# A change to a kernel

A Trainium2 kernel in raw Bass. Each change is traced through the code before it is run; then its result is given, and at the end why.

## The inputs

From the reference program:

~~~python
D_MODEL = 2048
BATCH = 1
SEQ = 256
DEPTH = 2
HEAD_DIM = 128
MIX_WIDTH = 2048
Q_BLOCK = 128
ROPE_THETA = 10000.0
EPS = 1e-6
MASKED = -1e30
FORCED = 1e9
NSA_HEADS = 8
NSA_KV_GROUPS = 2
NSA_CMP_LEN = 32
NSA_CMP_STRIDE = 16
NSA_CMP_HIDDEN = 256
NSA_SEL_LEN = 64
NSA_SEL_TOPN = 16
NSA_WINDOW = 512
DIFF_HEADS = 4
DIFF_QK_DIM = 64
DIFF_V_DIM = 128
DSA_HEADS = 12
DSA_KV_HEADS = 4
IDX_HEADS = 16
IDX_DIM = 64
DSA_TOPK_MAX = 256
MEM_HEADS = 4
MEM_LEN = 256
EVEN_SPLITS = (
    NSA_HEADS * HEAD_DIM,
    6 * NSA_KV_GROUPS * HEAD_DIM,
    NSA_HEADS * 3,
    NSA_HEADS * HEAD_DIM,
    DIFF_HEADS * 2 * DIFF_QK_DIM,
    DIFF_HEADS * 2 * DIFF_QK_DIM,
    DIFF_HEADS * DIFF_V_DIM,
    DIFF_HEADS * DIFF_V_DIM,
    MEM_HEADS * HEAD_DIM,
    MEM_HEADS * HEAD_DIM,
)
EVEN_IN = sum(EVEN_SPLITS)
ODD_IN = sum(ODD_SPLITS)
DEPTH_2 = 1
POOL_WIDTH = 1024
POOL_WINDOWS = (2, 4, 8, 16)
POOL_GROUPS = len(POOL_WINDOWS)
POOL_GROUP = POOL_WIDTH // POOL_GROUPS
def setup_inputs(seed=0):
    out = dict(first_inputs(seed))
    for name, value in second_inputs(seed + 1).items():
        if name != "x":
            out[name + "_2"] = value
    return out
def setup_inputs(seed=0):
    import zlib
    import numpy as np
    out = dict(_drawn_inputs(seed))
    spreads = {}
    factors = {'norm_gain': 3.049,
     'mem_norm_gain': 8.0,
     'mem_qk_gain': 8.0,
     'nsa_qk_gain': 8.0,
     'diff_qk_gain': 5.539,
     'diff_lambda': 7.103,
     'diff_subln_gain': 6.381,
     'dsa_qk_gain': 8.0,
     'g_mix_2': 4.806,
     'g_cross_2': 8.0,
     'g_mem_2': 8.0,
     'g_ffn_2': 64.0,
     'g_final_2': 7.839}
    for name, (base, spread) in spreads.items():
        noise = np.random.default_rng([zlib.crc32(name.encode()), seed]).standard_normal(out[name].shape)
        drawn = base * np.exp(spread * noise) if base else spread * noise
        out[name] = __import__('jax').numpy.asarray(drawn.astype(out[name].dtype))
    for name, factor in factors.items():
        out[name] = (out[name] * factor).astype(out[name].dtype)
    return out
~~~

## The kernel

This version passes the check below. Parts that the changes do not touch are left out, as marked.

~~~python
import math
from contextlib import ExitStack
import concourse.bass as bass
from concourse import mybir
import numpy as np
F32 = mybir.dt.float32
F32R = mybir.dt.float32r
BF16 = mybir.dt.bfloat16
I32 = mybir.dt.int32
U32 = mybir.dt.uint32
ALU = mybir.AluOpType
ACT = mybir.ActivationFunctionType
AX = mybir.AxisListType.X
P = 128
D = 2048
S = 256
NT = S // P
KC = D // P
# ... lines 19 to 22 left out
RAW = 4
COLS = 512
STEP_GZ, STEP_CI = 352, 368
N_CMP, CMP_STRIDE, CMP_LEN, CMP_HID = 15, 16, 32, 256
# ... lines 27 to 75 left out
def build_in(nc, A, out, ctx):
    def sb(name, shape, dt=F32):
        return ctx.enter_context(nc.sbuf_tensor(name, shape, dt))
    def sem(name):
        return ctx.enter_context(nc.semaphore(name))
    ps = ctx.enter_context(nc.psum_tensor("ps", [P, 8, 512], F32))
    sb("to_2048", [P, 480])
    x = sb("x", [P, NT, D])
    hT = sb("hT", [P, KC, 2, S], F32R)
    hT_hi, hT_lo = hT[:, :, 0], hT[:, :, 1]
    raw = sb("raw", [P, RAW, 2048])
    w_hi = sb("w_hi", [P, 2, 2048], F32R)
    w_lo = sb("w_lo", [P, 2, 2048], F32R)
# ... lines 89 to 96 left out
    gains = sb("gains", [P, 7, KC])
    small = sb("small", [P, 256])
    def W(off, *shape):
        n = int(np.prod(shape))
        assert off + n <= WORK, (off, shape)
        v = work[:, off:off + n]
        if len(shape) == 2:
            v = v.rearrange("p (a b) -> p a b", a=shape[0])
        elif len(shape) == 3:
            v = v.rearrange("p (a b c) -> p a b c", a=shape[0], b=shape[1])
        return v
# ... lines 108 to 110 left out
    item_used = sem("item_used")
# ... lines 112 to 137 left out
    o_used = sem("o_used")
    rel_ready = sem("rel_ready")
    relu_done = sem("relu_done")
    rel_used = sem("rel_used")
    const_in = sem("const_in")
    mem_in = sem("mem_in")
    mem_half = sem("mem_half")
    late_in = sem("late_in")
    bank_done = sem("bank_done")
    quarter_sq = sem("quarter_sq")
# ... lines 148 to 153 stand in the diff
    x_in = sem("x_in")
    fin_in = sem("fin_in")
    fin_sum = sem("fin_sum")
    fin_var = sem("fin_var")
    fin_sd = sem("fin_sd")
    dve_out = sem("dve_out")
    mix_hi = sem("mix_hi")
    mix_ready = sem("mix_ready")
    mix_lo = sem("mix_lo")
    gelu_done = sem("gelu_done")
# ... lines 164 to 187 left out
    class Gemm:
        def __init__(self, w, c0, c1, dst, step=COLS, order=(0, 1, 2, 3)):
# ... lines 190 to 195 left out
            for c in range(c0, c1, step):
# ... lines 197 to 199 left out
                for j in order if c == c0 else range(4):
                    at = 4 * KC // 4 * P * c + j * P * 4 * n
                    items.append(Item(w[at:at + P * 4 * n].rearrange("(p x) -> p x", p=P), (4, n)))
    class OutGemm:
        def __init__(self, w, parts, columns):
# ... lines 205 to 208 left out
            for j, c, _, _ in self.steps[0] + self.steps[1]:
                at = 4 * KC // 4 * P * COLS * c + j * P * 4 * COLS
# ... lines 211 to 280 left out
    QTR = 32
    PARTS = E1 // QTR
# ... lines 283 to 287 left out
    u_first = [n_static + QTR * order.index(("U", q)) for q in range(PARTS)]
    v_first = [n_static + QTR * order.index(("V", q)) for q in range(PARTS)]
    HALVED, HLOOPS = PARTS - 2, QTR // RAW // 2
    c_first = [QTR * (q + (q > HALVED)) for q in range(PARTS)]
    turn_counts = [(0, 0)]
    class Turn:
        def __init__(self, blocks, split=False, dve_only=False):
            self.first, self.blocks, self.split = len(turn_counts) - 1, blocks, split
            for b, (_, outs) in enumerate(blocks):
# ... lines 297 to 300 left out
                elif (self.first + b) % 2 == 0 and not dve_only:
# ... lines 302 to 311 left out
    def row_turn(src, gain, quarters=(0, 1, 2, 3), shift=0):
        blocks = []
        for k in [4 * q + e for q in quarters for e in (0, 2)]:
            blocks.append(([src[:, t, (k + i - shift) * P:(k + i - shift + 1) * P] for i in range(2) for t in range(NT)],
                           [(hT_hi[:, k + i], hT_lo[:, k + i], (i * S, (i + 1) * S),
# ... lines 317 to 442 left out
    CTS = [W(QTR * S * q, QTR, S) for q in range(2)]
    E1T = W(19936, S)
    E2T = W(20192, S)
    GT = W(20448, S)
    IOTA = W(20704, P)
    def WB(off, *shape):
        return W(off, int(np.prod(shape)) // 2).bitcast(BF16)
    hot_r = WB(16384, 2, TG, P).rearrange("p (b t r) -> p b t r", b=2, t=TG)
    hot_e = WB(17408, 2, TG, QTR).rearrange("p (b t e) -> p b t e", b=2, t=TG)
    hot_g = WB(17664, 2, 3, TG, QTR).rearrange("p (b n t e) -> p b n t e", b=2, n=3, t=TG)
# ... lines 453 to 458 stand in the diff
    V16 = W(12288, NT, 16, 16)
    I16F = W(12800, NT, 16, 16)
    CAND = W(13312, 8, 256)
    SC16 = W(15360, NT, 8, 16)
    CI16F = W(15616, NT, 8, 16)
    OTHER = 18432
    PICK = W(8192, 8, 256)
    KEYS = W(16128, NT, 3, P)
    SKN = W(16896, 2, P)
    MXK = W(16896, NT, 8)
# ... lines 469 to 484 left out
    def _(sp):
# ... lines 486 to 503 left out
        for n, (what, q) in enumerate(order):
            base, src = n_static + QTR * n, uu if what == "U" else vv
            if (what, q) == ("V", HALVED):
                for k in range(2):
                    with sp.Fori(0, HLOOPS) as i:
                        for s in range(RAW):
                            sp.wait_ge(lo_done, 4 * i + (base + 16 * k + s - RAW + 1))
                            rows = src[bass.ds(8 * i + (q * QTR + 2 * s), 2)][:, :, 1024 * (1 - k):1024 * (2 - k)]
# ... lines 512 to 514 left out
            with sp.Fori(0, QTR // RAW) as i:
                for s in range(RAW):
                    sp.wait_ge(lo_done, 4 * i + (base + s - RAW + 1))
                    sp.dma_start(raw[:, s], src[bass.ds(4 * i + (q * QTR + s), 1)].rearrange("a p c -> p (a c)")
# ... lines 519 to 533 left out
    class Steps:
# ... lines 535 to 546 left out
        def arrive(self):
            self.phase += 1
            self.eng.drain().then_inc(over, 1)
        def wait_all(self):
            self.eng.wait_ge(over, 3 * self.phase)
        def begin(self, g):
            self.slot, self.base = -1, g if isinstance(g, int) else 4 * g.first
# ... lines 554 to 560 left out
        def pair_at(self, slot):
            self.pairs += 1
            self.eng.drain().then_inc(both, 1)
            yield from self.until(slot)
            self.eng.wait_ge(both, 2 * self.pairs)
        def pair(self):
            self.pairs += 1
            self.eng.drain().then_inc(both, 1)
            self.eng.wait_ge(both, 2 * self.pairs)
        def hand(self):
            self.eng.drain().then_inc(handed, 1)
# ... lines 572 to 583 left out
    def _(pe):
# ... lines 585 to 608 left out
        def gemm(g, side=None, turned=None, turning=None):
            n_full = sum(w == g.step for w in g.widths)
            def group(i, q, width, turned=None, turning=None, order=(0, 1, 2, 3)):
                par = (g.first + q) % 2
                for j in range(4):
# ... lines 614 to 617 left out
                    for k in range(4):
                        c = 4 * order[j] + k
                        for t in range(NT):
                            o = ps[:, 2 * par + t, 0:width]
                            hi, lo = hT_hi[:, c, t * P:(t + 1) * P], hT_lo[:, c, t * P:(t + 1) * P]
                            wh = w_hi[:, j % 2, k * width:(k + 1) * width]
                            wl = w_lo[:, j % 2, k * width:(k + 1) * width]
                            pe.matmul(o, hi, wh, start=(j + k == 0), stop=False)
                            pe.matmul(o, hi, wl, start=False, stop=False)
                            mm = pe.matmul(o, lo, wh, start=False, stop=(j == 3 and k == 3))
                    mm.then_inc(item_used, 1)
# ... lines 629 to 634 left out
            def emptied(i):
                if not isinstance(i, int) or g.dve0 + i - 1 > 0:
# ... lines 637 to 640 left out
            if pairs:
# ... lines 642 to 647 left out
                with pe.Fori(first, pairs) as r:
# ... lines 649 to 655 left out
        def out_part(g, p, rows=None, ahead=0, turning=None, side=None):
# ... lines 657 to 660 left out
            for m, (j, c, begins, ends) in enumerate(steps):
# ... lines 662 to 670 left out
                for k in range(4):
                    for t in range(NT):
                        o = ps[:, 2 * ((g.first + n_sum) % 2) + t, :]
                        hi, lo = hT_hi[:, 4 * j + k, t * P:(t + 1) * P], hT_lo[:, 4 * j + k, t * P:(t + 1) * P]
                        wh, wl = w_hi[:, n % 2, k * COLS:(k + 1) * COLS], w_lo[:, n % 2, k * COLS:(k + 1) * COLS]
                        pe.matmul(o, hi, wh, start=begins and k == 0, stop=False)
                        pe.matmul(o, hi, wl, start=False, stop=False)
                        mm = pe.matmul(o, lo, wh, start=False, stop=ends and k == 3)
                mm.then_inc(item_used, 1)
# ... lines 680 to 703 left out
        def scores(n):
# ... lines 705 to 708 left out
            for i in range(2):
                o = ps[:, u["bank"], i * w:(i + 1) * w]
                if u["mask"] is not None:
                    pe.matmul(o, identb[:], u["mask"][:, u["tile"], 0:w], start=(i == 0), stop=False,
                              skip_group_check=True)
                    mm = pe.matmul(o, u["q"][i], u["k"][i][:, 0:w], start=False, stop=True, skip_group_check=True)
                else:
                    mm = pe.matmul(o, u["q"][i], u["k"][i][:, 0:w], start=(i == 0), stop=True,
                                   skip_group_check=True)
# ... lines 718 to 788 left out
        def cmp_gemm(side):
            for j in range(2):
                pe.wait_ge(evac_act, cmp_act0 - 1 + j)
                pe.wait_ge(evac_dve, cmp_dve0 - 1 + j)
                for q in range(4):
# ... lines 794 to 796 left out
                    for l in range(8):
                        o = ps[0:32, 2 * ((cmp_first + j) % 2), 0:CMP_HID]
                        hi, lo = c_hi[:, q % 2, l * 32:l * 32 + 32], c_lo[:, q % 2, l * 32:l * 32 + 32]
                        wh = w_hi[:, n % 2, l * CMP_HID:(l + 1) * CMP_HID]
                        wl = w_lo[:, n % 2, l * CMP_HID:(l + 1) * CMP_HID]
                        first, last = q + l == 0, q == 3 and l == 7
                        pe.matmul(o, hi, wh, start=first, stop=False)
                        pe.matmul(o, hi, wl, start=False, stop=False)
                        mm = pe.matmul(o, lo, wh, start=False, stop=last)
                    mm.then_inc(item_used, 1)
                    st.side(side, n)
        def first_side():
# ... lines 809 to 826 left out
            for j in range(2):
                for g in range(2):
                    for c in range(2):
                        mm = pe.matmul(ps[0:N_CMP, 7, (2 * j + g) * P:(2 * j + g + 1) * P],
                                       CHT[:, j, c, g * 16:g * 16 + N_CMP], W2[:, j, c], start=(c == 0), stop=(c == 1),
                                       skip_group_check=True)
# ... lines 833 to 841 left out
        def compressed(r):
            if r == 0:
                for t in range(NT):
                    for h in range(8):
                        mm = pe.matmul(ps[:, 2, t * P + h * 16:t * P + h * 16 + N_CMP], AQT[:, h, t * P:(t + 1) * P],
                                       KCT[:, h // 4, 0:N_CMP], start=(t + h == 0), stop=True, skip_group_check=True)
# ... lines 848 to 886 left out
        def index_side():
# ... lines 888 to 895 left out
            for v in range(16):
# ... lines 897 to 899 left out
                for i in range(2):
                    mm = pe.matmul(ps[:, 4 + v % 2, i * S:(i + 1) * S], IQT[:, b, t * P:(t + 1) * P], IKZ[:, i],
                                   start=(i == 0), stop=True, skip_group_check=True)
# ... lines 903 to 973 left out
        for j in range(4):
            n = 4 * co_first + j
            pe.wait_ge(lo_done, n + 1)
            for t in range(NT):
# ... lines 978 to 980 left out
                for k in range(4):
                    hi, lo = hT_hi[:, k, t * P:(t + 1) * P], hT_lo[:, k, t * P:(t + 1) * P]
                    wh, wl = w_hi[:, n % 2, k * 512:(k + 1) * 512], w_lo[:, n % 2, k * 512:(k + 1) * 512]
                    pe.matmul(o, hi, wh, start=(k == 0), stop=False)
                    pe.matmul(o, hi, wl, start=False, stop=False)
                    mm = pe.matmul(o, lo, wh, start=False, stop=(k == 3))
            mm.then_inc(item_used, 1)
# ... lines 988 to 1008 left out
        for g in range(4):
# ... lines 1010 to 1012 left out
            for j in range(4):
# ... lines 1014 to 1017 left out
                for k in range(4):
                    for c in range(4):
# ... lines 1020 to 1024 left out
                        pe.matmul(o, w_hi[:, n % 2, a:a + P], hT_hi[:, kc], start=first, stop=False,
                                  skip_group_check=True)
                        pe.matmul(o, w_hi[:, n % 2, a:a + P], hT_lo[:, kc], start=False, stop=False,
                                  skip_group_check=True)
                        mm = pe.matmul(o, w_lo[:, n % 2, a:a + P], hT_hi[:, kc], start=False, stop=last,
                                       skip_group_check=True)
                mm.then_inc(item_used, 1)
                if g == 0 and j < 2:
                    scaled_pair(j + 2)
                if g == 0 and j == 2:
                    turn(plan["sk"])
                if j == 2 and g > 0:
                    key_scores(g - 1)
        key_scores(3)
        st.meet()
        def activations(i, s, q):
# ... lines 1041 to 1063 stand in the diff
            b = s % 2
            pe.wait_ge(rows_ready, 4 * i + n)
            pe.wait_ge(hot_ready, 4 * i + n)
            pe.wait_ge(gate_used, 4 * i + n)
            for k in range(TG):
                o = ps[:, bank + b, k * QTR:(k + 1) * QTR]
                for n in range(3):
                    mm = pe.matmul(o, hot_r[:, b, k], hot_g[:, b, n, k], start=n == 0, stop=n == 2)
            mm.then_inc(gate_ready, 1)
        def outputs(i, s, q, first, last):
# ... lines 1074 to 1076 left out
            for b in range(8):
# ... lines 1078 to 1080 left out
                wh, wl = w_hi[:, s % 2, n * 512:(n + 1) * 512], w_lo[:, s % 2, n * 512:(n + 1) * 512]
                pe.matmul(o, ch, wh, start=first and b in fresh, stop=False, skip_group_check=True)
                pe.matmul(o, ch, wl, start=False, stop=False, skip_group_check=True)
                mm = pe.matmul(o, cl, wh, start=False,
                               stop=last and (q == PARTS - 1 or b < 4), skip_group_check=True)
                if last and b < 7:
                    mm.then_inc(bank_done, 1)
            mm.then_inc(item_used, 1)
        def half_outputs(i, s, k, first=False):
            pe.wait_ge(lo_done, 4 * i + (v_first[HALVED] + 16 * k + s + 1))
            for j in range(2):
# ... lines 1092 to 1096 left out
                for t in (1, 0):
                    if first and k == 1 and j + t == 0:
                        pe.wait_ge(gate_used, STEPS * (PARTS - 1) + 16 + 2)
                    for m in range(2):
# ... lines 1101 to 1103 left out
                        wh, wl = w_hi[:, s % 2, a:a + 512], w_lo[:, s % 2, a:a + 512]
                        pe.matmul(o, ch, wh, start=first and j == 0 and t == 0, stop=False, skip_group_check=True)
                        pe.matmul(o, ch, wl, start=False, stop=False, skip_group_check=True)
                        mm = pe.matmul(o, cl, wh, start=False, stop=False, skip_group_check=True)
                mm.then_inc(item_used if j else c_used, 1)
        LOOPS = QTR // RAW
        with pe.Fori(0, LOOPS) as i:
# ... lines 1111 to 1114 left out
        pe.drain().then_inc(gate_ready, 2)
        with pe.Fori(0, LOOPS) as i:
# ... lines 1117 to 1120 left out
        for q in range(PARTS):
            if q == HALVED:
                for k in range(2):
                    for s in range(RAW):
                        half_outputs(0, s, k, s == 0)
                    with pe.Fori(1, HLOOPS) as i:
# ... lines 1127 to 1131 left out
            with pe.Fori(1, LOOPS - 1) as i:
                for s in range(RAW):
                    outputs(i, s, q, False, False)
            for s in range(RAW):
                outputs(LOOPS - 1, s, q, False, s == RAW - 1)
            if q < HALVED:
                pe.wait_ge(flushed, 4 * q + 2)
                with pe.Fori(0, LOOPS) as i:
# ... lines 1140 to 1169 left out
    def _(act):
# ... lines 1171 to 1179 left out
        def split(q, s, size):
            if not isinstance(q, int) or 4 * q + s >= 2:
                act.wait_ge(item_used, 4 * q + (s - 1))
            act.wait_ge(landed[s], 16 * q + 16)
            act.activation(w_hi[:, s % 2, 0:size], raw[:, s, 0:size], ACT.Copy).then_inc(hi_done, 1)
# ... lines 1185 to 1201 left out
        def gemm(g, side=None, turned=None, turning=None, rows=None):
            def evac(i):
                if g.adds:
                    return
                act.wait_ge(item_used, 4 * (g.first + i) + 4)
                par, w = (g.first + i) % 2, g.widths[i]
                dst = g.dst[1 + i][:, 0, 0:w] if isinstance(g.dst, tuple) else g.dst[:, 0, i * g.step:i * g.step + w]
                act.wait_ge(norm_r, norms[0])
                act.activation(dst, ps[:, 2 * par, 0:w], ACT.Copy, scale=sm(NR)).then_inc(evac_act, 1)
# ... lines 1211 to 1249 left out
        def turn_steps(T):
            for b, (srcs, outs) in enumerate(T.blocks):
                n = T.first + b
                if T.split:
                    act.wait_ge(turn_ready, n + 1)
                    for hi, lo, (c0, c1), gain in outs:
                        act.activation(hi, ps[:, 4 + n % 4, c0:c1], ACT.Copy,
                                       scale=1.0 if gain is None else gain).then_inc(turn_act, 1)
                elif n % 2 == 0:
                    act.wait_ge(turn_ready, n + 1)
                    for dst, (r0, r1), (c0, c1), scale in outs:
# ... lines 1261 to 1263 left out
                        act.activation(dst, src, ACT.Copy, scale=scale or 1.0).then_inc(turn_act, 1)
# ... lines 1265 to 1269 left out
        def attend_steps(T):
            N = len(T.units)
            lag = 2 if T.aside and T.rework else 1
            for r in range(N + lag):
# ... lines 1274 to 1284 left out
                if r >= lag:
# ... lines 1286 to 1292 left out
                    act.activation(PTB[:, n % 2, 0:m], ps[:, pt, 0:m * P].rearrange("p (m q) -> p m q", m=m),
                                   ACT.Copy).then_inc(pt_ready, 1)
# ... lines 1295 to 1372 left out
        def block(m):
            if m >= 2:
                act.wait_ge(item_used, 4 * cmp_first + m - 1)
            act.activation(c_hi[:, m % 2], WINDOWS[:, m // 4, m % 4 * S:(m % 4 + 1) * S], ACT.Copy).then_inc(blk_hi, 1)
# ... lines 1377 to 1469 left out
        def compressed(r):
# ... lines 1471 to 1473 left out
            if r == 6:
                act.wait_ge(comp_mm, 2)
                act.activation(PCT, ps[:, 3, 0:2 * P].rearrange("p (t k) -> p t k", t=NT), ACT.Copy
# ... lines 1477 to 1484 left out
        def pool_side():
# ... lines 1486 to 1493 left out
            for b in range(2):
                act.activation(MIXT[:, 2 * b:2 * b + 2], ps[:, 4 + b, :].rearrange("p (a t) -> p a t", a=2), ACT.Copy)
# ... lines 1496 to 1502 left out
        def index_side():
# ... lines 1504 to 1513 left out
            for v in range(16):
# ... lines 1515 to 1523 left out
                elif v % 2 == 1:
# ... lines 1525 to 1550 left out
        act.activation(sm(144), sm(145), ACT.Copy)
# ... lines 1552 to 1567 left out
        def hidden(j):
            act.wait_ge(item_used, 4 * cmp_first + 4 * j + 4)
# ... lines 1570 to 1615 left out
        for c in range(8):
            act.wait_ge(mix_ready, c // 2 + 1)
            act.activation(hT_hi[:, c], ps[:, 4 + c // 2, (c % 2) * S:(c % 2 + 1) * S], ACT.Copy,
# ... lines 1619 to 1657 left out
        def scale_rows(q):
            act.activation(Y[:, 0, q * 512:(q + 1) * 512], x[:, 0, q * 512:(q + 1) * 512], ACT.Copy, scale=sm(NR)
# ... lines 1660 to 1666 left out
        def pq_evac(g):
            act.wait_ge(item_used, 4 * (pq_first + g) + 4)
            act.activation(PQT[:, 4 * g:4 * g + 2], ps[:, 2 * (g % 2), :].rearrange("p (a t) -> p a t", a=2),
                           ACT.Copy).then_inc(evac_act, 1)
        def take_scores(g):
            act.wait_ge(key_ready, 2 * g + 1)
            act.activation(SC[:, 0, 4 * g:4 * g + 4], ps[:, 4 + 2 * g % 4, :].rearrange("p (a t) -> p a t", a=4),
                           ACT.Copy).then_inc(key_act, 1)
        for g in range(4):
            for j in range(4):
                ahead(4 * (pq_first + g) + j, g == 3 and j == 3)
                if g + j == 0:
                    turn_pair("x4")
                if g == 0 and j == 2:
                    turn(plan["sk"])
                if j == 1 and g > 0:
                    pq_evac(g - 1)
                if j == 2 and g > 0:
                    take_scores(g - 1)
# ... lines 1686 to 1691 stand in the diff
            if q > 0:
                act.wait_ge(sums_done, 4 * i + ((q - 1) * QTR + s + 3))
# ... lines 1694 to 1704 stand in the diff
            for s in range(RAW):
                if q == 0 and s == RAW - 2:
                    st.pair()
                    act.activation(SC16, SC16, ACT.Exp)
                if s < RAW - 1 or q == 0:
                    u_split(LOOPS - 1, s, q)
# ... lines 1711 to 1716 stand in the diff
            act.activation(c_hi[:, s % 2], CTS[q % 2][:, bass.ds(4 * i + s, 1)].rearrange("p a t -> p (a t)"),
                           ACT.Copy).then_inc(c_hi_done, 1)
        LOOPS = QTR // RAW
        settle()
        u_part(0)
        turn(plan["keys"])
        st.pair()
        u_part(1)
        st.meet()
        def half_high(i, s, k, j):
            if j == 0:
                act.wait_ge(c_used, 4 * i + (16 * k + s))
            elif not isinstance(i, int) or 16 * k + 4 * i + s > 0:
                act.wait_ge(item_used, 4 * i + (v_first[HALVED] + 16 * k + s))
            act.activation(c_hi[:, j], CTS[HALVED % 2][:, bass.ds(8 * i + (2 * s + j), 1)].rearrange("p a t -> p (a t)"),
                           ACT.Copy).then_inc(c_hi_done, 1)
        def half_step(i, s, k, end=False):
# ... lines 1734 to 1737 left out
            elif k == 0:
                half_high(0, 0, 1, 0)
        for q in range(PARTS):
# ... lines 1741 to 1745 left out
            if q == HALVED:
                half_high(0, 0, 0, 0)
                for k in range(2):
                    with act.Fori(0, HLOOPS - 1) as i:
# ... lines 1750 to 1754 left out
            if q > HALVED:
                act.wait_ge(gate_used, STEPS * PARTS + 2)
                act.wait_ge(c_used, QTR)
# ... lines 1758 to 1761 left out
            if q < HALVED:
                u_split(LOOPS - 1, RAW - 1, q + 1)
            for s in range(RAW):
                v_step(0, s, False)
            with act.Fori(1, LOOPS - 1) as i:
                for s in range(RAW):
                    v_step(i, s, False)
            for s in range(RAW):
                v_step(LOOPS - 1, s, True)
            if q < HALVED:
                split(LOOPS - 1 + v_first[q] // 4 + 1, 1, 2048)
# ... lines 1773 to 1779 left out
                               accum_out=sm(128 + b)).then_inc(fin_sum, 1)
            act.wait_ge(fin_var, t + 1)
            act.activation(sm(138 + t), sm(136 + t), ACT.Sqrt).then_inc(fin_sd, 1)
        for t in range(NT):
            act.wait_ge(fin_r, t + 1)
            act.wait_ge(fin_mul, 2 * t + 2)
            act.activation(x[:, t, 0:1024], XG[:, t], ACT.Copy, scale=sm(136 + t)).then_inc(act_out, 1)
            act.wait_ge(act_out, t + 1)
            act.dma_start(out[0, t * P:(t + 1) * P, 0:1024], x[:, t, 0:1024]).then_inc(out_done, 16)
# ... lines 1789 to 1794 stand in the diff
                pool.wait_ge(fin_add, b + 1)
                piece = slice((b % 4) * 512, (b % 4 + 1) * 512)
                pool.tensor_tensor(XG[:, t, piece], x[:, t, piece], GFIN[:, piece], ALU.mult).then_inc(fin_mul, 1)
    @block.vector
    def _(dve):
        st = Steps(dve, dve_step)
        done = st.done
        sqs = [0]
        reworked = [0]
        norms = [0]
        def split(q, s, size):
            dve.wait_ge(hi_done, 4 * q + (s + 1))
            dve.tensor_tensor(w_lo[:, s % 2, 0:size], raw[:, s, 0:size], w_hi[:, s % 2, 0:size].bitcast(F32),
# ... lines 1808 to 1825 left out
        def gemm(g, side=None, turned=None, turning=None, normed=False):
            def evac(i):
                dve.wait_ge(item_used, 4 * (g.first + i) + 4)
                par, w = (g.first + i) % 2, g.widths[i]
                if g.adds:
                    for t in range(NT):
                        xs = x[:, t, i * g.step:i * g.step + w]
                        e = dve.tensor_tensor(xs, xs, ps[:, 2 * par + t, 0:w], ALU.add)
                else:
                    dst = g.dst[1 + i][:, 1, 0:w] if isinstance(g.dst, tuple) else g.dst[:, 1, i * g.step:i * g.step + w]
# ... lines 1836 to 1851 left out
        def out_part(g, p, rows=None, fore=0, turning=None, side=None):
            first, sum0, steps = g.part(p)
            n_sum = sum0
            def evac(m):
                dve.wait_ge(item_used, first + m + 1)
                for t in range(NT):
                    xs = x[:, t, steps[m][1] * COLS:(steps[m][1] + 1) * COLS]
                    e = dve.tensor_tensor(xs, xs, ps[:, 2 * ((g.first + n_sum) % 2) + t, :], ALU.add)
# ... lines 1860 to 1874 left out
        def norm_part(slot, short):
            if slot == (1 if short else 3):
                norms[0] += 1
                dve.wait_ge(norm_sum, 2 * norms[0])
                dve.tensor_scalar(sm(NSUM, 2), sm(NSUM, 2), 1.0 / D, EPS, ALU.mult, ALU.add).then_inc(norm_var, 1)
# ... lines 1880 to 1886 left out
        def turn_steps(T):
            for b, (srcs, outs) in enumerate(T.blocks):
# ... lines 1889 to 1898 left out
                elif n % 2 == 1:
# ... lines 1900 to 1913 left out
        def attend_steps(T):
            N = len(T.units)
            lag = 2 if T.aside and not T.rework else 3
            for r in range(N + lag):
# ... lines 1918 to 1923 left out
                if 1 <= r <= N:
# ... lines 1925 to 1928 left out
                    if u["kind"] == "dilated":
# ... lines 1930 to 1932 left out
                        dve.tensor_reduce(sm(RSUM + c, 2), pb, AX, ALU.add).then_inc(a_ready, 1)
# ... lines 1934 to 1936 left out
                    if u["kind"] == "diff":
# ... lines 1938 to 1940 left out
                        dve.scalar_tensor_tensor(out=p0, in0=p1, scalar=sm(RINV + c + 1), in1=p0,
                                                 op0=ALU.mult, op1=ALU.add).then_inc(a_ready, 1)
# ... lines 1943 to 1947 left out
                if r >= lag:
# ... lines 1949 to 1954 left out
                    if u["kind"] == "gated" and not u["sets"]:
                        for i in range(2):
                            y = u["dst"][:, i * P:(i + 1) * P]
                            e = dve.scalar_tensor_tensor(out=y, in0=o[:, i], scalar=sm(RINV + c + i), in1=y,
                                                         op0=ALU.mult, op1=ALU.add)
                    elif u["kind"] == "diff":
# ... lines 1961 to 1970 left out
        def rotate_steps(src, dst, n, dh, C, Sn, r=None, rows=P, ta=TA, tb=TB_):
# ... lines 1972 to 1986 left out
            done(dve.tensor_tensor(dst, nc_, nb, ALU.add))
# ... lines 1988 to 1990 left out
        def qk_steps(jobs, mid, rope_table, at=None, off0=0, scratch=(SQ, TA, TB_, TAB)):
# ... lines 1992 to 1994 left out
            for src, n, dh, g, scale, rope, where in jobs:
# ... lines 1996 to 1998 left out
                dve.tensor_reduce(small[0:rows, SS + off:SS + off + n], hv(W(sq, n * dh)[0:rows], n), AX,
                                  ALU.add).then_inc(sq_free, 1)
# ... lines 2001 to 2005 left out
            for (src, n, dh, *_), o in zip(jobs, offs):
                rows = src.shape[0]
                v = small[0:rows, SS + o:SS + o + n]
                dve.tensor_scalar(v, v, 1.0 / dh, EPS, ALU.mult, ALU.add)
# ... lines 2010 to 2081 left out
        def windows(j):
            t4 = WINDOWS[:, j].rearrange("p (l g c) -> p l g c", l=CMP_LEN, g=2)
            src = RAWT[:, 2 * j:2 * j + 2]
            for g in range(2):
                w = src[:, g].rearrange("p (c l) -> p l c", l=CMP_STRIDE)
                for h in range(2):
                    e = dve.tensor_tensor(t4[:, 16 * h:16 * h + 16, g, 0:N_CMP], w[:, :, h:h + N_CMP],
                                          PET[:, j, 16 * h:16 * h + 16].unsqueeze(2).broadcast_to([P, 16, N_CMP]),
                                          ALU.add)
            done(e)
        def lambdas():
            done(dve.tensor_tensor(LAM[:, 0], LAM[:, 0], LAM[:, 1], ALU.mult))
            done(dve.tensor_tensor(LAM[:, 2], LAM[:, 2], LAM[:, 3], ALU.mult))
            dve.tensor_reduce(sm(LAMC + 2), LAM[:, 0], AX, ALU.add)
            dve.tensor_reduce(sm(LAMC + 3), LAM[:, 2], AX, ALU.add)
# ... lines 2097 to 2100 left out
        def first_side():
# ... lines 2102 to 2124 left out
            done(dve.tensor_scalar(sm(LAMC + 4), sm(LAMC + 4), -(0.8 - 0.6 * math.exp(0.0)), None, ALU.add))
# ... lines 2126 to 2176 left out
        def compressed(r):
            if r == 1:
                done(dve.tensor_scalar(VB, VIS, -1.0, -MASKED, ALU.add, ALU.mult))
                dve.wait_ge(comp_mm, 1)
                for t in range(NT):
# ... lines 2182 to 2184 left out
                    done(dve.tensor_tensor(pc, pc, bh8(VB[:, t, 0:N_CMP]), ALU.add))
# ... lines 2186 to 2188 left out
            if r == 3:
                dve.wait_ge(comp_exp, 1)
                for t in range(NT):
                    pc = PC[:, t].rearrange("p (h c) -> p h c", h=8)
                    done(dve.tensor_tensor(pc, pc, VIS[:, t].unsqueeze(1).broadcast_to([P, 8, 16]), ALU.mult))
                    done(dve.tensor_reduce(MX[:, t], pc, AX, ALU.add))
# ... lines 2195 to 2198 left out
            if r in (11, 14):
# ... lines 2200 to 2202 left out
                for h in range(8):
                    y = Y[:, t, h * P:(h + 1) * P]
                    e = dve.scalar_tensor_tensor(out=y, in0=ps[:, 2 + h // 4, (h % 4) * P:(h % 4 + 1) * P],
                                                 scalar=GATE[:, t, 3 * h:3 * h + 1], in1=y, op0=ALU.mult, op1=ALU.add)
# ... lines 2207 to 2215 left out
        def rotate_part(c0):
            for t in range(NT):
# ... lines 2218 to 2227 left out
                done(dve.tensor_tensor(x2, r[2], r[3], ALU.add))
        def pool_side():
# ... lines 2230 to 2237 left out
            done(dve.tensor_scalar(kk, ang, 1.0 / (2 * math.pi), 12582912.0, ALU.mult, ALU.add))
            done(dve.tensor_scalar(kk, kk, -12582912.0, None, ALU.add))
# ... lines 2240 to 2248 left out
            for c in parts:
                done(dve.scalar_tensor_tensor(out=ang, in0=kk, scalar=-c, in1=ang, op0=ALU.mult, op1=ALU.add))
            done(dve.tensor_scalar(ANG_R[:, :, 1], ang, math.pi, -math.pi, ALU.min, ALU.max))
            done(dve.tensor_scalar(tmp2, ang, math.pi / 2, None, ALU.is_gt))
            done(dve.scalar_tensor_tensor(out=ang, in0=tmp2, scalar=-2 * math.pi, in1=ang, op0=ALU.mult, op1=ALU.add))
            done(dve.tensor_scalar(ang, ang, math.pi / 2, None, ALU.add))
# ... lines 2255 to 2268 left out
        def index_side():
# ... lines 2270 to 2292 left out
            for v in range(16):
                t, b = v // 8, v % 8
                dve.wait_ge(relu_done, v + 1)
                for i in range(2):
                    e = dve.scalar_tensor_tensor(
                        out=accs[t], in0=W(SCR + 512 * (v % 2) + S * i, S),
                        scalar=C_PROJ[:, t, 3648 + 2 * b + i:3649 + 2 * b + i],
                        in1=causal[:, t] if b + i == 0 else accs[t], op0=ALU.mult, op1=ALU.add)
# ... lines 2301 to 2307 left out
                elif v % 2 == 1:
# ... lines 2309 to 2384 left out
        for c in range(8):
            dve.wait_ge(mix_hi, c - c % 2 + 2)
            dve.scalar_tensor_tensor(out=hT_lo[:, c], in0=ps[:, 4 + c // 2, (c % 2) * S:(c % 2 + 1) * S],
                                     scalar=sm(176 + c), in1=hT_hi[:, c].bitcast(F32), op0=ALU.mult,
# ... lines 2389 to 2408 left out
        for j in range(4):
            ahead(4 * co_first + j, j == 3)
            dve.wait_ge(item_used, 4 * co_first + j + 1)
            for t in range(NT):
                xs = x[:, t, j * 512:(j + 1) * 512]
                e = dve.tensor_tensor(xs, xs, ps[:, 2 * (j % 2) + t, :], ALU.add)
# ... lines 2415 to 2417 left out
        done(dve.tensor_reduce(sm(NSUM, 2), sm(SQUARES, 8).rearrange("p (t q) -> p t q", t=NT), AX, ALU.add))
        dve.tensor_scalar(sm(NSUM, 2), sm(NSUM, 2), 1.0 / D, EPS, ALU.mult, ALU.add).then_inc(norm_var, 1)
# ... lines 2420 to 2431 left out
        def pq_evac(g):
            dve.wait_ge(item_used, 4 * (pq_first + g) + 4)
# ... lines 2434 to 2452 left out
        def choose():
# ... lines 2454 to 2461 left out
            for t in range(NT):
                vv = V16[:, t].rearrange("p (h j) k -> p h j k", j=2)
                done(dve.tensor_tensor(CAND.rearrange("p h (a b) -> p h a b", a=16),
                                       vv[:, :, 0].unsqueeze(3).broadcast_to([P, 8, 16, 16]),
                                       vv[:, :, 1].unsqueeze(2).broadcast_to([P, 8, 16, 16]), ALU.add))
# ... lines 2467 to 2472 left out
            for j in range(2):
                done(dve.tensor_copy(CI16F.rearrange("p t h k -> p (t h) k"), CI16U[:, 1 + j]))
                for t in range(NT):
# ... lines 2476 to 2483 left out
                    done(dve.tensor_reduce(hv(KEYS[:, t, j], 8), pk, AX, ALU.add))
# ... lines 2485 to 2495 left out
        for g in range(4):
            for j in range(4):
# ... lines 2498 to 2506 left out
                elif g > 1 or j > 2 and g > 0:
# ... lines 2508 to 2512 left out
        LOOPS = QTR // RAW
        def u_split(i, s, q):
            split(i + (u_first[q] // 4 + (s + 2) // 4), (s + 2) % 4, 2048)
        settle()
        spent = 0.0
        for n in range(QTR - 2):
            u_split(n // 4, n % 4, 0)
# ... lines 2520 to 2524 left out
        u_split(LOOPS - 1, RAW - 2, 0)
        st.pair()
        for t in range(NT):
            done(dve.tensor_reduce(MXK[:, t], SC16[:, t], AX, ALU.add))
# ... lines 2529 to 2532 left out
        dve.drain().then_inc(sums_done, 1)
        turn(plan["keys"])
        dve.drain().then_inc(gate_used, 2)
        u_split(LOOPS - 1, RAW - 1, 0)
        st.pair()
        def hots(i, s, g):
            dve.wait_ge(gate_ready, 4 * i + (g * STEPS + s + 1))
            tokens = bass.ds(4 * TG * i + TG * s, TG)
            dve.tensor_tensor(hot_e[:, s % 2], IOTA_B[:, g * QTR:(g + 1) * QTR].unsqueeze(1).broadcast_to([P, TG, QTR]),
                              E2B[:, tokens].unsqueeze(2).broadcast_to([P, TG, QTR]), ALU.is_equal
# ... lines 2543 to 2547 left out
            dve.tensor_tensor(hot_g[:, s % 2], hot_e[:, s % 2].unsqueeze(1).broadcast_to([P, 3, TG, QTR]),
                              GATES[:, :, tokens].unsqueeze(3).broadcast_to([P, 3, TG, QTR]), ALU.mult
                              ).then_inc(hot_ready, 1)
        def weigh(i, s, g, bank=2):
            dve.wait_ge(gate_ready, 4 * i + (g * STEPS + s + 3))
            c = CTS[g % 2][:, :, bass.ds(4 * TG * i + TG * s, TG)]
            dve.tensor_tensor(c, c, ps[:, bank + s % 2, 0:TG * QTR].rearrange("p (t e) -> p e t", t=TG), ALU.mult
                              ).then_inc(gate_used, 1)
        def add_halves(i, s, q):
            dve.wait_ge(item_used, 4 * i + (u_first[q] + s + 1))
            dve.tensor_reduce(CTS[q % 2][:, bass.ds(4 * i + s, 1)].rearrange("p a t -> p (a t)"),
                              ps[:, s % 2, :].rearrange("p (n t) -> p t n", n=2), AX, ALU.add).then_inc(sums_done, 1)
        def weave(q, g):
            def step(i, s, last=False):
                more = not (last and s == RAW - 1)
                if more:
                    hots(i + (s + 1) // RAW, (s + 1) % RAW, g)
                    u_split(i, s, q)
                elif g == HALVED:
# ... lines 2567 to 2570 left out
            with dve.Fori(0, LOOPS - 1) as i:
                for s in range(RAW):
                    step(i, s)
            for s in range(RAW):
                step(LOOPS - 1, s, True)
        dve.drain().then_inc(sums_done, 1)
# ... lines 2577 to 2586 left out
        def half_low(i, s, k, j):
            dve.wait_ge(c_hi_done, 8 * i + (c_first[HALVED] + 32 * k + 2 * s + j + 1))
            dve.tensor_tensor(c_lo[:, j], CTS[HALVED % 2][:, bass.ds(8 * i + (2 * s + j), 1)].rearrange("p a t -> p (a t)"),
                              c_hi[:, j].bitcast(F32), ALU.subtract).then_inc(c_lo_done, 1)
        def half_step(i, s, k, end=False):
# ... lines 2592 to 2594 left out
            if k == 1 and isinstance(i, int) and i + s == 0:
                for b in (2, 3):
                    xs = x[:, 0, b * 512:(b + 1) * 512]
                    dve.wait_ge(item_used, v_first[HALVED] + 16)
                    dve.tensor_tensor(xs, xs, ps[:, b, :], ALU.add).then_inc(flushed, 1)
# ... lines 2600 to 2606 left out
            elif k == 0:
# ... lines 2608 to 2610 left out
        for q in range(PARTS):
            def low_c(i, s):
                dve.wait_ge(c_hi_done, 4 * i + (c_first[q] + s + 1))
                dve.tensor_tensor(c_lo[:, s % 2], CTS[q % 2][:, bass.ds(4 * i + s, 1)].rearrange("p a t -> p (a t)"),
# ... lines 2615 to 2620 left out
            if q == HALVED:
                half_low(0, 0, 0, 0)
                for k in range(2):
# ... lines 2624 to 2626 left out
                    with dve.Fori(k, HLOOPS - 1) as i:
# ... lines 2628 to 2633 left out
            if q < HALVED:
                u_split(LOOPS - 1, RAW - 1, q + 1)
# ... lines 2636 to 2639 left out
            with dve.Fori(1, LOOPS - 1) as i:
                for s in range(RAW):
                    v_step(i, s, False)
            for s in range(RAW):
                v_step(LOOPS - 1, s, True)
            def bank_ends(b):
                if b < 7:
                    dve.wait_ge(bank_done, 7 * (q - (q > HALVED)) + b + 1)
                else:
                    dve.wait_ge(item_used, v_first[q] + QTR)
# ... lines 2650 to 2657 left out
        def variance(t):
            dve.wait_ge(fin_sum, 4 * t + 4)
            done(dve.tensor_reduce(sm(136 + t), sm(128 + 4 * t, 4), AX, ALU.add))
            dve.tensor_scalar(sm(136 + t), sm(136 + t), 1.0 / D, EPS, ALU.mult, ALU.add).then_inc(fin_var, 1)
# ... lines 2662 to 2695 left out
    def cut(w, step=COLS):
# ... lines 2697 to 2729 left out
~~~

## The check

Each version is built for the chip and then run in the instruction-level simulator with its race detector on. The run must end, and the outputs must be finite and agree with the reference within bounds. A version can fail by a data race, a semaphore race, a deadlock, NaN or inf, wrong values, a read of memory that it has not written, or a refusal by the build. The simulator fills memory that was never written with NaN and refuses most reads of bytes that still belong to an earlier tile.

## Change 1, to the kernel above

~~~diff
--- before.py
+++ after.py
@@ -148,6 +148,8 @@
     rows_act = sem("rows_act")
     rows_dve = sem("rows_dve")
     c_used = sem("c_used")
+    pool_sums = sem("pool_sums")
+    halves = sem("halves")
     fin_add = sem("fin_add")
     fin_mul = sem("fin_mul")
     fin_r = sem("fin_r")
@@ -453,6 +455,7 @@
     GATES = WB(18432, 3, S).rearrange("p (n t) -> p n t", n=3)
     E1B, E2B, IOTA_B = WB(18816, S), WB(18944, S), WB(19072, P)
     REST = W(19136, 2, S)
+    HALVES = W(20832, 2, 2 * S)
     PQT = W(0, KC, S)
     SKT = W(4096, 2, P)
     SC = W(8192, NT, 16, P)
@@ -1041,23 +1044,16 @@
             pe.wait_ge(lo_done, 4 * i + (u_first[q] + s + 1))
             if q > 0:
                 pe.wait_ge(sums_done, 4 * i + ((q - 1) * QTR + s + 1))
-                for k0 in range(0, KC, 2):
-                    for k in (k0, k0 + 1):
-                        pe.matmul(ps[:, s % 2, :], w_hi[:, s % 2, k * P:(k + 1) * P],
-                                  hT[:, k].rearrange("p n t -> p (n t)"), start=(k == 0), stop=False,
-                                  skip_group_check=True)
-                    for k in (k0, k0 + 1):
-                        mm = pe.matmul(ps[:, s % 2, 0:S], w_lo[:, s % 2, k * P:(k + 1) * P], hT_hi[:, k], start=False,
-                                       stop=(k == KC - 1), skip_group_check=True)
-                mm.then_inc(item_used, 1)
-                return
-            pe.wait_ge(gelu_done, 4 * i + (s + 1))
-            o = ps[:, s % 2, 0:S]
-            for k in range(KC):
-                wh, wl = w_hi[:, s % 2, k * P:(k + 1) * P], w_lo[:, s % 2, k * P:(k + 1) * P]
-                pe.matmul(o, wh, hT_hi[:, k], start=(k == 0), stop=False)
-                pe.matmul(o, wh, hT_lo[:, k], start=False, stop=False)
-                mm = pe.matmul(o, wl, hT_hi[:, k], start=False, stop=(k == KC - 1))
+            else:
+                pe.wait_ge(halves, 4 * i + (s + 1))
+            for k0 in range(0, KC, 2):
+                for k in (k0, k0 + 1):
+                    pe.matmul(ps[:, s % 2, :], w_hi[:, s % 2, k * P:(k + 1) * P],
+                              hT[:, k].rearrange("p n t -> p (n t)"), start=(k == 0), stop=False,
+                              skip_group_check=True)
+                for k in (k0, k0 + 1):
+                    mm = pe.matmul(ps[:, s % 2, 0:S], w_lo[:, s % 2, k * P:(k + 1) * P], hT_hi[:, k], start=False,
+                                   stop=(k == KC - 1), skip_group_check=True)
             mm.then_inc(item_used, 1)
         def dense(i, s, g, bank=2):
             n = g * STEPS + s + 1
@@ -1686,6 +1682,7 @@
         pq_evac(3)
         take_scores(3)
         act.drain().then_inc(gelu_done, 2)
+        act.drain().then_inc(halves, 2)
         st.meet()
         def activate(i, s, q):
             c = CTS[q % 2][:, bass.ds(4 * i + s, 1)].rearrange("p a t -> p (a t)")
@@ -1694,11 +1691,23 @@
                 act.activation(c, c, ACT.Gelu_apprx_tanh).then_inc(gelu_done, 1)
                 return
             act.wait_ge(item_used, 4 * i + (u_first[q] + s + 1))
-            act.activation(c, ps[:, s % 2, 0:S], ACT.Gelu_apprx_tanh).then_inc(gelu_done, 1)
+            act.wait_ge(pool_sums, 4 * i + (s + 1))
+            act.activation(HALVES[:, s % 2], ps[:, s % 2, :], ACT.Copy).then_inc(halves, 1)
+            if s > 0:
+                gelu(i, s - 1)
+            elif not isinstance(i, int) or i > 0:
+                gelu(i - 1, RAW - 1)
+        def gelu(i, s):
+            act.wait_ge(pool_sums, 4 * i + (s + 3))
+            c = CTS[0][:, bass.ds(4 * i + s, 1)].rearrange("p a t -> p (a t)")
+            act.activation(c, c, ACT.Gelu_apprx_tanh).then_inc(gelu_done, 1)
         def u_split(i, s, q):
             split(i + (u_first[q] // 4 + (s + 2) // 4), (s + 2) % 4, 2048)
         def u_part(q):
-            with act.Fori(0, LOOPS - 1) as i:
+            for s in range(RAW):
+                u_split(0, s, q)
+                activate(0, s, q)
+            with act.Fori(1, LOOPS - 1) as i:
                 for s in range(RAW):
                     u_split(i, s, q)
                     activate(i, s, q)
@@ -1711,6 +1720,8 @@
                 activate(LOOPS - 1, s, q)
                 if q == 0 and s == RAW - 2:
                     st.pair()
+            if q == 0:
+                gelu(LOOPS - 1, RAW - 1)
         def high(i, s, q):
             if not isinstance(i, int) or 4 * i + s >= 2 or q > HALVED and s == 1:
                 act.wait_ge(item_used, 4 * i + (v_first[q] + s - 1))
@@ -1789,6 +1800,12 @@
         act.wait_ge(out_done, 64)
     @block.gpsimd
     def _(pool):
+        pool.drain().then_inc(pool_sums, 2)
+        with pool.Fori(0, QTR // RAW) as i:
+            for s in range(RAW):
+                pool.wait_ge(halves, 4 * i + (s + 3))
+                c = CTS[0][:, bass.ds(4 * i + s, 1)].rearrange("p a t -> p (a t)")
+                pool.tensor_tensor(c, HALVES[:, s % 2, 0:S], HALVES[:, s % 2, S:2 * S], ALU.add).then_inc(pool_sums, 1)
         pool.wait_ge(fin_in, 16)
         for t in range(NT):
             for b in range(4 * t, 4 * t + 2):
~~~

### Trace

1. Hunks, in order.
 - Semaphores `pool_sums` and `halves` are added.
 - `HALVES = W(20832, 2, 2 * S)` is a new SBUF view of 1024 fp32, two slots of 512.
 - PE `activations`: q = 0 takes the 512-column form, banks 0 and 1, and waits on `halves` instead of `gelu_done`.
 - ACT: a second drain adds 2 to `halves`.
 - ACT `activate` for q = 0 copies the bank to `HALVES`. `gelu` runs one step later, in place on `CTS[0]`.
 - `u_part`: first trip unrolled, loop from 1, and a closing `gelu(LOOPS - 1, RAW - 1)`.
 - Pool: a drain adds 2 to `pool_sums`, then 32 adds from `HALVES` into `CTS[0]`.

2. Space. `IOTA = W(20704, P)` ends at 20832, so `HALVES` occupies 20832..21856. It overlaps none of the printed views `E1T`, `E2T`, `GT`, `IOTA`, `REST` (19136..19648), `E1B`, `GATES`. `OTHER = 18432` has no printed size. The value of `WORK` and the views on lines 317 to 442 are left out, so the assert `off + n <= WORK` cannot be evaluated here. Nothing printed contradicts it.

3. The arithmetic of the PE block. For each k, `w_hi` times `hT[:, k]` viewed as (n t) puts hi·hi in columns 0..255 and hi·lo in 256..511. `w_lo` times `hT_hi` adds to 0..255. `start` is set only for k = 0, and that matmul covers all 512 columns of the bank, so every later write accumulates onto written columns. As the Trainium skill's PSUM page states, a start clears the whole bank's bits on the quadrants written; here that is the group's own first matmul, and the other group in flight lives in the other bank. Left half plus right half gives the three products of the old code. The output is 512 fp32, exactly one bank.

4. PE waits for q = 0. `pe.wait_ge(halves, 4 * i + (s + 1))` with step n = 4i + s.
 - n = 0 needs 1 and n = 1 needs 2: both come from the drain's 2, placed after `pq_evac(3)` and `take_scores(3)`.
 - n = 2 needs 3: copy 0 has finished, and bank 0 is its bank.
 - n = 17 needs 18: copies 0..15 done; bank 1 was last read by copy 15.
 - n = 31 needs 32: copies 0..29 done, bank 1 by copy 29.
 Does the upper half of banks 0 and 1 now meet some older reader? DVE's share of the query evacuation is before `st.meet()`, through which all three engines pass. The removed `gelu_done` wait guarded only the bank read, which the copy now does.

5. ACT copy. `act.wait_ge(pool_sums, 4 * i + (s + 1))`: n = 0 needs 1, n = 1 needs 2, met by Pool's initial 2. n = 2 needs 3, so sum 0 has finished with slot 0. n = 31 needs 32, so sums 0..29 are done, and slot 1 was last read by sum 29. Slot reuse is closed by that wait.

6. Pool. `pool.wait_ge(halves, 4 * i + (s + 3))`: n = 0 needs 3 = 2 + copy 0; n = 31 needs 34 = 2 + 32 copies. The reads see written data. Operands are SBUF fp32 with GpSimd writing SBUF; PSUM is never touched by it, which the skill's GPSIMD page forbids. Consecutive adds read and write different slots and rows, so the warning there about one Pool instruction reading what another core wrote does not arise.

7. Does Pool overwrite live data? `CTS[0]` is floats 0..8191, shared with `PQT` (0..4095) and `SKT` (from 4096), which key scoring reads on PE. Pool's first add follows copy 0, which follows ACT's `st.meet()`, and PE meets after `key_scores(3)`. That chain orders the writes.

8. `gelu`. `pool_sums` at n' + 3: gelu 0 needs 3, one sum; gelu 31 needs 34, all 32 sums. Within activate n, the call is gelu(n − 1). At s = 0 with a loop variable it is `gelu(i - 1, RAW - 1)`: wait 4(i − 1) + 6 = 4i + 2, equal to n − 1 + 3; row 4(i − 1) + 3 is 3 at i = 1. The first trip, i = 0 as an int, skips it at s = 0. Tail i = 7, s = 0 does gelu(6, 3). Coverage: 0..30 in `activate`, 31 by the closing call; each once. `gelu` is defined after `activate` but before any call. `gelu_done` still totals 2 + 32, so its later counts do not shift.

9. Circularity. Copy n needs PE n and sum n − 2; sum n needs copy n; gelu n − 1 needs sum n − 1, which needs copy n − 1, already issued. PE n needs copy n − 2. Every edge points to an earlier step or an earlier stage. Pool has no wait before its loop, and `fin_in` comes after it.

10. `u_part(1)` with the peeled trip: i = 0 as an int passes through `split`, whose index is `u_first[1] // 4` plus a small term, and `wait_ge(sums_done, s + 3)`. Trips 0, 1..6 and 7 still make 32.

11. Hand-over to q = 1. PE's first q = 1 item wants `sums_done` at 1, and DVE's first printed drain follows a `st.pair()`. ACT's pair at `s == RAW - 2` now follows copy 30, so bank 0 is empty by then. The next value, 2, comes from DVE's drain after the later pair, and ACT's pair after `turn(plan["keys"])` now follows copy 31 and gelu 31. Bank 1 and all of `CTS[0]` are complete before `weigh` multiplies into `CTS[0]`; gelu 31 waited on sum 31, so Pool's writes are covered too. The exact pairing is partly left out (lines 2520 to 2524 and 2529 to 2532), but ACT's copies stand where its bank reads stood.

12. Semaphore ownership. `halves` is raised by ACT alone and `pool_sums` by Pool alone, each initial 2 coming from a drain ahead of the units. No wait can be met by a competing engine's increment.

13. Weighing. No data race, lost wait or cycle follows from the printed lines. The riskiest new access is Pool's write into `CTS[0]` followed by the in-place gelu; `act.wait_ge(pool_sums, 4 * i + (s + 3))` closes it. The residual uncertainty is the unseen size of `WORK` and unseen neighbours above 20832. The forecast is that the version passes.

Verdict before the run: it passes the check (chance of passing: 83 in 100).

### Result

The version passed the check. It also gave the right result on a Trainium2 chip.

## Why change 1 passed

A near version deadlocked:

~~~text
DeadlockException: Deadlock detected!
simulate(): machine quiescent with 51 timeline(s) still parked — deadlock:
  core 0 I-14423: parked on SemWait { wait: SyncWait { sync_type: semaphore, id: 106, ant_name: Some("item_used"), wait_mode: sem_ge_imm, wait_value: Some(245), wait_reg: None }, receive_overhead_ns: 4 }
  core 0 I-18410: parked on SemWait { wait: SyncWait { sync_type: semaphore, id: 104, ant_name: Some("hi_done"), wait_mode: sem_ge_imm, wait_value: Some(247), wait_reg: None }, receive_overhead_ns: 7 }
[cut]
~~~

From that version to this one:

~~~diff
--- before.py
+++ after.py
@@ -1683,4 +1683,5 @@
         take_scores(3)
         act.drain().then_inc(gelu_done, 2)
+        act.drain().then_inc(halves, 2)
         st.meet()
         def activate(i, s, q):
~~~

The easiest place to break was the start of the new ring between PE and ACT. For the first unit PE executes `pe.wait_ge(halves, 4 * i + (s + 1))`, a wait for 1, where it used to wait on `gelu_done`. The only repeating increment of `halves` is ACT's copy, and that copy stands behind `act.wait_ge(item_used, 4 * i + (u_first[q] + s + 1))`, which needs PE's first unit. Each side waits on the other unless `act.drain().then_inc(halves, 2)` grants both empty banks beforehand. That drain follows ACT's last reads of `pq_evac(3)` and `take_scores(3)`.

The near version lacks exactly that line and quiesced. Its message fits. DVE's `split` waits for `hi_done` 247, which is item 246. ACT's `split` of item 246 waits for `item_used` 245, so item 244 was never consumed. As `u_split` runs two items ahead, item 244 is likely the first q = 0 unit. The PE entry is not among the printed ones, so its park on `halves` is likely rather than shown.

The rule comes from the code: a consumer-release semaphore on which the producer's first unit already waits for 1 must start with credits, here one per free slot. With credits of 2, unit 2 waits for 3, which is copy 0 of the same bank.

The trace in hindsight. The forecast was right. Step 4 decided it: units 0 and 1 need 1 and 2, "both come from the drain's 2"; step 9 then follows the edges without a cycle. Recounted: unit 31 needs 32, which is copies 0 to 29; Pool's last wait is 34, which is 2 plus 32 copies; gelu 31 needs 34; `HALVES` ends at 21856. Step 2 rested on the left-out `WORK` and views, and step 11 partly on left-out DVE lines. The clean build settles the `WORK` assert, and the passed check with its race detector speaks against a conflict over the bytes above 20832. The result on the chip was right as well.

To carry over. When a change moves a producer's first wait to a new semaphore whose regular increments come only after that producer's output, find the initial credits, match them to the number of free slots, and check that they are issued after the slots' earlier readers, or that a barrier such as `st.meet()` orders the producer's first write after those readers.
